# A change to a kernel

A Trainium2 kernel in Tile for eight cores. Each change is traced through the code before it is run; then its result is given, and at the end why.

## The inputs

From the reference program:

~~~python
D_MODEL = 1024
BATCH = 1
SEQ = 256
DEPTH = 2
ATTN_HEAD_DIM = 64
ATTN_HEADS = D_MODEL // 256
ATTN_V_DIM = 2 * ATTN_HEAD_DIM
ATTN_QK_WIDTH = ATTN_HEADS * 2 * ATTN_HEAD_DIM
ATTN_V_WIDTH = ATTN_HEADS * ATTN_V_DIM
Q_BLOCK = 128
ROPE_THETA = 10000.0
SSM_GROUP_CH = 16
SSM_GROUPS = D_MODEL // 32
SSM_WIDTH = SSM_GROUPS * SSM_GROUP_CH
SSM_STATE = 64
SSM_DT_MIN = 1e-3
SSM_DT_MAX = 1e-1
N_BRANCHES = 2
OFF_K = ATTN_QK_WIDTH
OFF_V = OFF_K + ATTN_QK_WIDTH
OFF_U = OFF_V + ATTN_V_WIDTH
OFF_G = OFF_U + SSM_WIDTH
IN_WIDTH = OFF_G + N_BRANCHES * D_MODEL
D_FF = 256 * ((8 * D_MODEL // 3 + 255) // 256)
N_EXPERTS = 8
TOP_K = 2
MOE_BLOCK = 256
RMS_EPS = 1e-6
kernel_name = "hybrid_diffattn_s5_moe_encoder"
~~~

The reference program's inputs, by name, type and shape, before any split over the cores:

~~~text
x: bfloat16 [1, 256, 1024]
norm_mix: bfloat16 [2, 1024]
w_in: bfloat16 [2, 1024, 4096]
attn_lambda: bfloat16 [2, 4, 64]
attn_subln: bfloat16 [2, 128]
ssm_lam_re: bfloat16 [2, 2, 32, 64]
ssm_lam_im: bfloat16 [2, 2, 32, 64]
ssm_log_dt: bfloat16 [2, 2, 32]
ssm_b_re: bfloat16 [2, 2, 32, 64, 16]
ssm_b_im: bfloat16 [2, 2, 32, 64, 16]
ssm_c_re: bfloat16 [2, 2, 32, 16, 64]
ssm_c_im: bfloat16 [2, 2, 32, 16, 64]
ssm_d: bfloat16 [2, 512]
w_glu: bfloat16 [2, 512, 512]
w_branch: bfloat16 [2, 2, 512, 1024]
w_out: bfloat16 [2, 1024, 1024]
norm_ffn: bfloat16 [2, 1024]
ffn_w1: bfloat16 [1, 1024, 2816]
ffn_w3: bfloat16 [1, 1024, 2816]
ffn_w2: bfloat16 [1, 2816, 1024]
moe_router: bfloat16 [1, 1024, 8]
moe_w1: bfloat16 [1, 8, 1024, 2816]
moe_w3: bfloat16 [1, 8, 1024, 2816]
moe_w2: bfloat16 [1, 8, 2816, 1024]
norm_final: bfloat16 [1024]
~~~

## The kernel

This version passes the check below. Parts that the changes do not touch are left out, as marked.

~~~python
import math
from collections import deque
from contextlib import ExitStack
import numpy as np
import ml_dtypes
import concourse.bass as bass
import concourse.tile as tile
from concourse import mybir
BF = mybir.dt.bfloat16
F32 = mybir.dt.float32
ALU = mybir.AluOpType
ACTF = mybir.ActivationFunctionType
AX = mybir.AxisListType
NK = 73
TWO_PI = 6.283185
MAGIC = 12582912.0
EPS = 1e-6
def input_shard_spec():
    ab = ("core_a", "core_b", "hbm")
    return {
        "x": (None, ab, None),
        "ssm_lam_re": (None, None, ab, None),
# ... lines 23 to 45 left out
        for pair in range(2):
# ... lines 47 to 67 left out
def kernel(tc, ins, outs):
    nc = tc.nc
    V, A, G, S, P = nc.vector, nc.scalar, nc.gpsimd, nc.sync, nc.tensor
# ... lines 71 to 74 left out
    RG = [list(range(8))]
    W0, W1, W2, W3 = 2, 3, 6, 8
    with ExitStack() as st:
# ... lines 78 to 86 left out
        def mmps(shape, dt=F32, name="mm"):
            return ps.tile(shape, dt, name=name, tag="mm")
        xb = wk.tile([128, 256], BF, name="xb")
        S.dma_start(out=xb[:], in_=ins["x"].rearrange("o j (fq f) -> (o j fq) f", fq=4))
        cf = cst.tile([128, cf_np.shape[1]], F32, name="cf")
        cb = cst.tile([128, 384], BF, name="cb")
        A.preload_act_table(ACTF.Exp)
        onesf = wk.tile([128, 128], F32, name="onesf")
        V.memset(onesf[:], 1.0)
        neghalf = cst.tile([128, 1], F32, name="neghalf")
        V.memset(neghalf[:], -0.5)
        wd = cst.tile([128, 512], BF, name="wd")
# ... lines 99 to 104 left out
        econ = cst.tile([128, 1], F32, name="econ")
        G.memset(econ[:], math.e)
        def gain(src, name, eng=S):
            t = cst.tile([128, 256], BF, name=name)
            ap = src.rearrange("(fq f) -> fq f", fq=4)
            apb = bass.AP(ap.tensor, ap.offset, [[0, 32], [256, 4], [1, 256]])
            return t, (lambda: eng.dma_start(out=t[:], in_=apb))
# ... lines 112 to 114 left out
        dm = pd.tile([128, 512], F32, name="dm")
        def warm(n_):
            for i_ in range(n_):
                P.matmul(dm[:], wd[:, 0:128], wd[:], start=True, stop=True)
        def smps(shape, dt=F32, name="sm"):
            return pq.tile(shape, dt, name=name, tag="sm")
        raw = []
        def load_raw(l, go, go2):
            pr = wk.tile([8, 128], BF, name=f"pr{l}")
            ld = wk.tile([4, 2], BF, name=f"ld{l}")
            dd = wk.tile([2, 32], BF, name=f"dd{l}")
            bt = wk.tile([128, 2, 4, 16], BF, name=f"bt{l}")
            ct = wk.tile([64, 2, 128], BF, name=f"ct{l}")
            raw.append((pr, ld, dd, bt, ct))
            go(S.dma_start, out=pr[0:4, :], in_=ins["ssm_lam_re"][l].rearrange("d (pair g) p -> (d pair) (g p)", g=2))
            go(S.dma_start, out=pr[4:8, :], in_=ins["ssm_lam_im"][l].rearrange("d (pair g) p -> (d pair) (g p)", g=2))
            go(S.dma_start, out=ld[:], in_=ins["ssm_log_dt"][l].rearrange("d (pair g) -> (d pair) g", g=2))
            E = A if l == 0 else S
            for ri, ncn in enumerate(("ssm_c_re", "ssm_c_im")):
                cs = ins[ncn][l].rearrange("d (pair g) h p -> g (d pair) h p", g=2)
                for g in range(2):
                    go2(E.dma_start, out=ct[:, ri, 64 * g:64 * g + 64], in_=cs[g])
            for ri, nb in enumerate(("ssm_b_re", "ssm_b_im")):
                go2(S.dma_start, out=bt[:, ri], in_=ins[nb][l].rearrange("d (pair g) p h -> (g p) (d pair) h", g=2))
            go2(E.dma_start, out=dd[:], in_=ins["ssm_d"][l].rearrange("(pair c) -> pair c", pair=2))
            go2(E.dma_start, out=lamt[l][:], in_=ins["attn_lambda"][l].partition_broadcast(128))
            if l == 0:
                go2(E.dma_start, out=subln[:], in_=ins["attn_subln"].rearrange("l e -> e l"), allow_slow_non_contiguous=True)
        lamt = [cst.tile([128, 4, 64], BF, name=f"lamt{l}") for l in range(2)]
        subln = cst.tile([128, 2], BF, name="subln")
        raw_late = []
        load_raw(0, lambda f, **k: f(**k), lambda f, **k: raw_late.append((f, k)))
        xn_r = [exb.tile([128, 8, 256], BF, name=f"xn_r{i}") for i in range(2)]
        rs_r = [exb.tile([128, 8, 256], BF, name=f"rs_r{i}") for i in range(2)]
        a_r = [exb.tile([128, 8, 128], BF, name="a_r")] * 2
        s_r = [exb.tile([128, 4, 256], BF, name="s_r")] * 2
        h_r = xn_r[1][:].rearrange("p a f -> p (a f)")
        g_r = exb.tile([128, 2], F32, name="g_r")
# ... lines 153 to 158 left out
        def exchange(dst, src, dst_tile, **pat):
            sem = sems.pop(0)
            inc = cc.remote_dma_broadcast_einops(dst, src, remote_sem=sem, **pat)
            return lambda: cc.wait_inc(sem, inc, acquire=[dst_tile[:]])
# ... lines 163 to 165 left out
        SYNC = mybir.DependencyInfo(mybir.DependencyClass.Sync, mybir.DependencyReason.DATA)
        pending = deque()
        def release(n, marker):
            for _ in range(n):
                if pending:
                    d = pending.popleft()()
                    tc.add_manual_dep(d.ins, marker.ins.name, SYNC, reason="load window")
        def defer(fn, *a, **k):
            pending.append(lambda: fn(*a, **k))
        NC1, NC2 = 256, 256 + 4 * NK + 128
        xcur = wk.tile([128, 256], F32, name="x0", tag="xcur", bufs=2)
# ... lines 177 to 179 left out
        identf, iota = cf[:, 128:256], cf[:, NC2:NC2 + 256]
        identb, tri, ones = cb[:, 0:128], cb[:, 128:256], cb[:, 256:384]
        def load_win(l, go):
            w = ovl.tile([128, 8, 704], BF, name=f"win{l}", offset=0)
            src = ins["w_in"][l].rearrange("(k p) c -> p k c", p=128)
            go[0](S.dma_start, out=w[:, :, 0:64], in_=src[:, :, bass.ds(1536 + pid * 64, 64)])
            go[1](S.dma_start, out=w[:, :, 64:192], in_=src[:, :, bass.ds(512 + head * 128, 128)])
            go[2](S.dma_start, out=w[:, :, 192:320], in_=src[:, :, bass.ds(1024 + head * 128, 128)])
            go[3](S.dma_start, out=w[:, :, 320:448], in_=src[:, :, bass.ds(head * 128, 128)])
            go[4](S.dma_start, out=w[:, :, 448:576], in_=src[:, :, bass.ds(2048 + pid * 128, 128)])
            go[5](S.dma_start, out=w[:, :, 576:704], in_=src[:, :, bass.ds(3072 + pid * 128, 128)])
            return w
        def now(f, **k):
            f(**k)
        win = [load_win(0, [now, defer, defer, defer, defer, defer]), None]
        rk = cst.tile([128, 2, 128], F32, name="ropek")
        defer(S.dma_start, out=rk[:], in_=rope_d[0:256, :].rearrange("(t p) c -> p t c", p=128))
        rq = cst.tile([128, 128], F32, name="ropeq")
        defer(S.dma_start, out=rq[:], in_=rope_d[bass.ds(half * 128 + 256, 128), :])
        def load_mix(l, go):
            def T(shape, name, o):
                return ovl.tile(shape, BF, name=f"{name}{l}", offset=11264 + o)
            wg = T([128, 4, 512], "wg", 0)
            wb0 = T([128, 4, 128], "wb0", 4096)
            wb1 = T([128, 4, 128], "wb1", 5120)
            wo = T([128, 1024], "wo", 6144)
            wgp = ovl.tile([128, 4, 4, 128], BF, name=f"wgp{l}", offset=36864)
            g4 = ins["w_glu"][l].rearrange("(R k x) n -> k R x n", k=4, x=16)
            b4 = ins["w_branch"][l, 1].rearrange("(R k x) n -> k R x n", k=4, x=16)
            for k in range(4):
                go(S.dma_start, out=wg[:, k], in_=g4[k])
            for k in range(4):
                go(S.dma_start, out=wb1[:, k], in_=b4[k])
            go(S.dma_start, out=wb0[:], in_=ins["w_branch"][l, 0].rearrange("(h e) n -> e h n", e=128))
            go(S.dma_start, out=wo[:], in_=ins["w_out"][l])
            def perm():
                for k in range(4):
                    G.tensor_copy(out=wgp[:, :, k].rearrange("p a (R x) -> p a R x", x=16),
                                  in_=wg[:].rearrange("p a (R k x) -> p a k R x", k=4, x=16)[:, :, k])
            return wgp, wb0, wb1, wo, perm
        mixw = [load_mix(0, defer), None]
        wr = cst.tile([128, 8, 8], F32, name="wr")
        wrb = wk.tile([128, 8, 8], BF, name="wrb")
        f1 = ovl.tile([128, 8, 352], BF, name="f1", offset=19456)
        f3 = ovl.tile([128, 8, 352], BF, name="f3", offset=19456 + 5632)
        f2 = ovl.tile([128, 3, 1024], BF, name="f2", offset=19456 + 11264)
        load_raw(1, defer, defer)
        for i, (nm, l) in enumerate((("norm_ffn", 0), ("norm_mix", 1))):
            t_, ld_ = gain(ins[nm][l], f"g{nm}{l}")
            (g_ffn if i == 0 else g_mix)[l] = t_
            pending.append(ld_)
        defer(S.dma_start, out=f1[:], in_=ins["ffn_w1"][0].rearrange("(k p) f -> p k f", p=128))
        defer(S.dma_start, out=f3[:], in_=ins["ffn_w3"][0].rearrange("(k p) f -> p k f", p=128))
        defer(S.dma_start, out=f2[:, 0:2], in_=ins["ffn_w2"][0, 0:256].rearrange("(k p) d -> p k d", p=128))
        defer(S.dma_start, out=f2[0:96, 2], in_=ins["ffn_w2"][0, 256:352])
        defer(S.dma_start, out=cf[:, NC2:], in_=cf_d[:, NC2:])
        defer(S.dma_start, out=cb[:, 128:384], in_=cb_d[:, 128:384])
        defer(S.dma_start, out=wrb[:], in_=ins["moe_router"][0].rearrange("(k p) e -> p k e", p=128))
        g_ffn[1], ld_ = gain(ins["norm_ffn"][1], "gffn1")
        pending.append(ld_)
        g_fin, ld_ = gain(ins["norm_final"], "gfin")
        pending.append(ld_)
        WINDOWS = dict(mixA0=31, mixB0=4, rs0=2, ag1=8, rs1=5, mixA1=11, mixB1=3, rs2=3)
        def insert(at, fn):
            tail = [pending.popleft() for _ in range(at)]
            rest = list(pending)
            pending.clear()
            pending.extend(tail)
            r = fn()
            pending.extend(rest)
            return r
        m1 = big.tile([128, 11, 8, 256], BF, name="m1", offset=0)
        m3a = big.tile([128, 5, 8, 256], BF, name="m3a", offset=45056)
        m3b = None
        mview = [ins[nm][0, 0].rearrange("(k p) (j c) -> j p k c", p=128, c=256) for nm in ("moe_w1", "moe_w3")]
        def load_m(i, j):
            t = m1[:, j] if i == 0 else (m3a[:, j] if j < 5 else m3b[:, j - 5])
            return S.dma_start(out=t, in_=mview[i][j])
        for j in range(11):
            defer(load_m, 0, j)
            defer(load_m, 1, j)
        def rstd_of(ssum_ps, n, name):
            ms = wk.tile([128, 1], F32, name="ms" + name, tag="ms", bufs=2)
            V.tensor_scalar(out=ms[:], in0=ssum_ps, scalar1=1.0 / n, scalar2=EPS, op0=ALU.mult, op1=ALU.add)
            r = wk.tile([128, 1], F32, name="rs" + name, tag="rstd", bufs=2)
            G.tensor_tensor(out=r[:], in0=ms[:], in1=neghalf[:], op=ALU.pow)
            return r
        def norm_rstd(x, name, hook=lambda i: None, w0=W0, w1=W1):
            sq = wk.tile([128, 256], F32, name="sq" + name, tag="sq", bufs=1)
            ss = wk.tile([128, 1], F32, name="ss" + name, tag="ss", bufs=2)
            A.activation(out=sq[:], in_=x[:], func=ACTF.Square, accum_out=ss[:])
            hook(0)
            warm(w0)
            pt = smps([128, 1], name="pt" + name)
            P.matmul(pt[:], blk, ss[:], start=True, stop=True)
            r = rstd_of(pt[:], 1024.0, name)
            hook(1)
            warm(w1)
            return r
        def norm_ag(x, g, dst, name, hook=lambda i: None, w0=W0, w1=W1):
            r = norm_rstd(x, name, hook, w0, w1)
            xn = wk.tile([128, 256], BF, name="xn" + name, tag="xn", bufs=2)
            V.scalar_tensor_tensor(out=xn[:], in0=x[:], scalar=r[:], in1=g[:], op0=ALU.mult, op1=ALU.mult)
            hook(2)
            pt = smps([128, 2, 32, 4], BF, name="tp" + name)
            for dd in range(2):
                P.transpose(pt[:, dd].rearrange("p j q -> p (j q)"), xn[:, dd * 128:(dd + 1) * 128], identb)
            pay = wk.tile([128, 4, 2, 32], BF, name="pay" + name, tag="pay", bufs=2)
            mk_ = V.tensor_copy(out=pay[:], in_=pt[:].rearrange("p d j q -> p q d j"))
            warm(W2)
            exchange(dst[:], pay[:].rearrange("p a b c -> p (a b c)"), dst, repeat="R p f -> S p R f")()
            return mk_
        def rs_send(psums, scale, dst, name, scale_ap=None):
            part = wk.tile([128, 2, 4, 256], BF, name="part" + name, tag="part")
            for t in range(2):
                for n in range(2):
                    o = part[:, t, 2 * n:2 * n + 2].rearrange("p a b -> p (a b)")
                    sc = scale if scale_ap is None else scale_ap[:, t:t + 1]
                    if n == 0:
                        A.activation(out=o, in_=psums[t][n], func=ACTF.Copy, scale=sc)
                    else:
                        mk_ = V.tensor_scalar(out=o, in0=psums[t][n], scalar1=sc, scalar2=None, op0=ALU.mult)
            exchange(dst[:], part[:].rearrange("p t q f -> p (t q) f"), dst,
                     rearrange="R (S q) tf f -> S (q tf) R f", sizes=dict(q=16))()
            return mk_
        def rs_pre(x, name):
            acc = smps([128, 256], name="acc" + name)
            P.matmul(acc[:], identf, x[:], start=True, stop=False)
            return acc
        def rs_recv(acc, src, name):
            for r in range(8):
                P.matmul(acc[:], identb, src[:, r], start=False, stop=(r == 7))
            xn = wk.tile([128, 256], F32, name="x" + name, tag="xcur", bufs=2)
            V.tensor_copy(out=xn[:], in_=acc[:])
            return xn, acc
        mxst = ExitStack()
        wx = mxst.enter_context(tc.sbuf_pool(name="wx", bufs=1))
        smz = wx.tile([128, 2, 4, 4, 32], BF, name="smz")
        V.memset(smz[:], 0.0)
        caz = ovl.tile([128, 2, 4, 8, 32], BF, name="caz", offset=40960)
        V.memset(caz[:], 0.0)
        zw = cst.tile([128, 128], BF, name="zw")
        V.memset(zw[:], 0.0)
        def bc(ap, shape):
            return ap.broadcast_to(shape)
        lams = [None, None]
        def pexp(o, i, shape):
            G.tensor_tensor(out=o, in0=econ[:].broadcast_to(shape) if len(shape) == 2 else econ[:].unsqueeze(2).broadcast_to(shape), in1=i, op=ALU.pow)
        def lam_prep(l):
            lam_init = 0.8 - 0.6 * math.exp(-0.3 * l)
            t = wx.tile([128, 2, 64], F32, name=f"lamp{l}", tag="lamp")
            V.tensor_tensor(out=t[:], in0=lamt[l][:, 0:4:2], in1=lamt[l][:, 1:4:2], op=ALU.mult)
            r = wx.tile([128, 2], F32, name=f"lamr{l}", tag="lamr")
            V.reduce_sum(out=r[:], in_=t[:], axis=AX.X)
            e = wx.tile([128, 2], F32, name=f"lame{l}", tag="lame")
            pexp(e[:], r[:], [128, 2])
            nl = cst.tile([128, 1], F32, name=f"nlam{l}")
            V.tensor_tensor(out=nl[:], in0=e[:, 1:2], in1=e[:, 0:1], op=ALU.subtract)
            V.tensor_scalar(out=nl[:], in0=nl[:], scalar1=-lam_init, scalar2=None, op0=ALU.add)
            lams[l] = nl
        def s5_prep(l, out, wp):
            pr, ld, dd, bt, ct = raw[l]
            n = f"s5_{l}_"
            ldx = wp.tile([4, 2, 64], BF, name=n + "ldx")
            V.tensor_copy(out=ldx[:], in_=bc(ld[:].unsqueeze(2), [4, 2, 64]))
            tp = smps([128, 16], BF, name=n + "tp")
            P.transpose(tp[:, 0:8], pr[:], identb[0:8, 0:8])
            P.transpose(tp[:, 8:12], ldx[:].rearrange("p g q -> p (g q)"), identb[0:4, 0:4])
            par = wp.tile([128, 12], F32, name=n + "par")
            V.tensor_copy(out=par[:], in_=tp[:, 0:12])
            lre, lim, ldt = par[:, 0:4], par[:, 4:8], par[:, 8:12]
            dt = wp.tile([128, 4], F32, name=n + "dt")
            A.activation(out=dt[:], in_=ldt, func=ACTF.Exp)
            yield
            nn = wp.tile([128, 4], F32, name=n + "nn")
            n2 = wp.tile([128, 4], F32, name=n + "n2")
            V.tensor_tensor(out=nn[:], in0=lre, in1=lre, op=ALU.mult)
            V.tensor_tensor(out=n2[:], in0=lim, in1=lim, op=ALU.mult)
            V.tensor_tensor(out=nn[:], in0=nn[:], in1=n2[:], op=ALU.add)
            V.reciprocal(out=nn[:], in_=nn[:])
            rt = wp.tile([128, 2, 4], F32, name=n + "rt")
            V.tensor_tensor(out=rt[:, 0], in0=lre, in1=dt[:], op=ALU.mult)
            V.scalar_tensor_tensor(out=rt[:, 1], in0=lim, scalar=1.0 / (2 * math.pi), in1=dt[:], op0=ALU.mult, op1=ALU.mult)
            mg = wp.tile([128, 4, 9], F32, name=n + "mg")
            V.tensor_tensor(out=mg[:], in0=bc(rt[:, 0].unsqueeze(2), [128, 4, 9]), in1=mult[:, :, 0:9], op=ALU.mult)
            mge = wp.tile([128, 4, 9], F32, name=n + "mge")
            A.activation(out=mge[:], in_=mg[:], func=ACTF.Exp)
            if l == 0:
                A.preload_act_table(ACTF.Sin)
            ua = wp.tile([128, 2, 4, NK], F32, name=n + "ua")
            ua_at = wp.last
            V.tensor_tensor(out=ua[:, 1], in0=bc(rt[:, 1].unsqueeze(2), [128, 4, NK]), in1=mult, op=ALU.mult)
            rr = wp.tile([128, 2, 4, NK], F32, name=n + "rr")
            yield
            V.tensor_scalar(out=ua[:, 0], in0=ua[:, 1], scalar1=0.25, scalar2=None, op0=ALU.add)
            V.tensor_scalar(out=rr[:], in0=ua[:], scalar1=MAGIC, scalar2=-MAGIC, op0=ALU.add, op1=ALU.add)
            yield
            V.tensor_tensor(out=rr[:, :, :, 0:9], in0=ua[:, :, :, 0:9], in1=rr[:, :, :, 0:9], op=ALU.subtract)
            trigs = wp.tile([128, 2, 4, 9], F32, name=n + "trig")
            A.activation(out=trigs[:], in_=rr[:, :, :, 0:9], func=ACTF.Sin, scale=TWO_PI)
            V.tensor_tensor(out=rr[:, :, :, 9:73], in0=ua[:, :, :, 9:73], in1=rr[:, :, :, 9:73], op=ALU.subtract)
            trigb = wx.tile([128, 2, 4, 64], BF, name=n + "trigb", tag="trigb")
            A.activation(out=trigb[:], in_=rr[:, :, :, 9:73], func=ACTF.Sin, scale=TWO_PI)
            A.preload_act_table(ACTF.Silu if l else ACTF.Exp)
            lrn = wp.tile([128, 2, 4], F32, name=n + "lrn")
            V.tensor_tensor(out=lrn[:, 0], in0=lre, in1=nn[:], op=ALU.mult)
            V.tensor_tensor(out=lrn[:, 1], in0=lim, in1=nn[:], op=ALU.mult)
            yield
            pw = wp.tile([128, 2, 4, 9], F32, name=n + "pw")
            for ri in range(2):
                V.tensor_tensor(out=pw[:, ri], in0=mge[:], in1=trigs[:, ri], op=ALU.mult)
            cps = smps([128, 2, 64], BF, name=n + "cps")
            for ri in range(2):
                P.transpose(cps[:, ri], ct[:, ri], identb[0:64, 0:64])
            cT = wp.tile([128, 2, 4, 16], F32, name=n + "cT")
            cv = cps[:].rearrange("p r (c h) -> p r c h", h=16)
            A.activation(out=cT[:], in_=cv, func=ACTF.Copy)
            dx = wp.tile([2, 4, 32], BF, name=n + "dx")
            V.tensor_copy(out=dx[:], in_=bc(dd[:].unsqueeze(1), [2, 4, 32]))
            tpd = smps([128, 2], BF, name=n + "tpd")
            P.transpose(tpd[:], dx[:].rearrange("p g q -> p (g q)"), identb[0:2, 0:2])
            dcol = wp.tile([128, 2], F32, name=n + "dcol")
            V.tensor_copy(out=dcol[:], in_=tpd[:])
            m2 = wp.tile([128, 4, 4, 8, 16], F32, name=n + "m2")
            def prod(eng, o, a, pwv, k0, nk):
                eng.tensor_tensor(out=o, in0=bc(a.unsqueeze(2), [128, 4, nk, 16]),
                                  in1=bc(pwv[:, :, k0:k0 + nk].unsqueeze(3), [128, 4, nk, 16]), op=ALU.mult)
            prod(G, m2[:, 0], cT[:, 0], pw[:, 0], 0, 8)
            prod(G, m2[:, 1], cT[:, 1], pw[:, 1], 0, 8)
            prod(G, m2[:, 2], cT[:, 0], pw[:, 1], 0, 8)
            prod(G, m2[:, 3], cT[:, 1], pw[:, 0], 0, 8)
            arm = wp.tile([128, 4], F32, name=n + "arm")
            V.tensor_scalar(out=arm[:], in0=pw[:, 0, :, 8], scalar1=-1.0, scalar2=None, op0=ALU.add)
            ai = pw[:, 1, :, 8]
            ww = wp.tile([128, 2, 4], F32, name=n + "ww")
            t1 = wp.tile([128, 4, 4], F32, name=n + "t1")
# ... lines 416 to 418 left out
            V.tensor_tensor(out=t1[:, 3], in0=arm[:], in1=lrn[:, 1], op=ALU.mult)
            V.tensor_tensor(out=ww[:, 0], in0=t1[:, 0], in1=t1[:, 1], op=ALU.add)
            V.tensor_tensor(out=ww[:, 1], in0=t1[:, 2], in1=t1[:, 3], op=ALU.subtract)
            yield
            wq = wp.tile([128, 2, 4, 4], F32, name=n + "wq")
            q = wp.tile([128, 4, 4, 4], F32, name=n + "q")
# ... lines 425 to 428 left out
            V.tensor_tensor(out=q[:, 3], in0=wib_, in1=pw[:, 0, :, 0:4], op=ALU.mult)
            V.tensor_tensor(out=wq[:, 0], in0=q[:, 0], in1=q[:, 1], op=ALU.subtract)
            V.tensor_tensor(out=wq[:, 1], in0=q[:, 2], in1=q[:, 3], op=ALU.add)
            yield
            m = wp.tile([128, 4, 4, 4, 16], F32, name=n + "m", at=ua_at)
            smc = wp.tile([128, 2, 4, 4, 16], BF, name=n + "smc")
            prod(V, m[:, 0], bt[:, 0], wq[:, 0], 0, 4)
            prod(V, m[:, 1], bt[:, 1], wq[:, 1], 0, 4)
            yield
            V.tensor_tensor(out=smc[:, 0], in0=m[:, 0], in1=m[:, 1], op=ALU.subtract)
            prod(V, m[:, 2], bt[:, 0], wq[:, 1], 0, 4)
            yield
            prod(V, m[:, 3], bt[:, 1], wq[:, 0], 0, 4)
            V.tensor_tensor(out=smc[:, 1], in0=m[:, 2], in1=m[:, 3], op=ALU.add)
            yield
            sm = smz
            for ri in range(2):
                for g in range(2):
                    hp = slice(64 * g, 64 * g + 64)
                    A.activation(out=sm[hp, ri, :, :, 16 * g:16 * g + 16], in_=smc[hp, ri], func=ACTF.Copy)
            sw = wx.tile([128, 2, 4, 128], BF, name=n + "sw", tag="sw")
            tps = mmps([128, 2, 4, 128], BF, name=n + "tps")
            for ri in range(2):
                for c in range(4):
                    P.transpose(tps[:, ri, c], sm[:, ri, c].rearrange("p b h -> p (b h)"), identb)
            A.activation(out=sw[:], in_=tps[:], func=ACTF.Copy)
            d0 = wx.tile([128, 4, 64], F32, name=n + "d0", tag="d0")
            rho = wp.tile([128, 2, 4], F32, name=n + "rho")
            V.tensor_tensor(out=rho[:, 0], in0=mge[:, :, 8], in1=mge[:, :, 8], op=ALU.mult)
            V.tensor_tensor(out=rho[:, 1], in0=rho[:, 0], in1=rho[:, 0], op=ALU.mult)
            V.tensor_copy(out=d0[:], in_=bc(rho[:, 1].unsqueeze(2), [128, 4, 64]))
            V.memset(d0[:, :, 0:1], 0.0)
            out.update(sw=sw, trigb=trigb, d0=d0)
            yield
            ca = caz
            lam_prep(l)
            cac = wp.tile([128, 2, 4, 8, 16], BF, name=n + "cac", at=ua_at)
            V.tensor_tensor(out=cac[:, 0], in0=m2[:, 0], in1=m2[:, 1], op=ALU.subtract)
            yield
            V.scalar_tensor_tensor(out=cac[:, 1].rearrange("p a b c -> p (a b c)"), in0=m2[:, 2].rearrange("p a b c -> p (a b c)"), scalar=-1.0,
                                   in1=m2[:, 3].rearrange("p a b c -> p (a b c)"), op0=ALU.mult, op1=ALU.subtract)
# ... lines 470 to 488 left out
            tt = wx.tile([128, 2, 4, 32], BF, name=n + "tt", tag="tt")
            tf = wp.tile([128, 2, 4, 32], F32, name=n + "tf")
# ... lines 491 to 494 left out
        class Scratch:
            def __init__(self, base, size):
                self.off, self.end = base, base + size
            def tile(self, shape, dt, name, at=None):
                nb = int(np.prod(shape[1:])) * (2 if dt == BF else 4)
                nb = (nb + 31) // 32 * 32
                if at is None:
                    at = self.off
                    self.off += nb
                    assert self.off <= self.end, (self.off, self.end)
                t = big.tile(shape, dt, name=name, offset=at)
                self.last = at
                return t
        def start_prep(l):
            s5w[l] = {}
            return s5_prep(l, s5w[l], Scratch(45056 + 5 * 4096, 6 * 4096))
        def pump(g, k):
            if g is None:
                return
            for _ in range(k):
                if next(g, 0) == 0:
                    return
        phalf = P.partition_id() % 2
        s5w = [None, None]
        gen0 = start_prep(0)
        def hook0(i):
            if i == 0:
                A.dma_start(out=cf[:, NC1:NC2], in_=cf_d[:, NC1:NC2])
                for f, k in raw_late:
                    f(**k)
                G.affine_select(out=identf, in_=onesf[:], pattern=[[-1, 128]], compare_op=ALU.is_equal, fill=0.0, base=0, channel_multiplier=1)
            else:
                pump(gen0, 1)
        mk_ag0 = norm_ag(xb, g_mix[0], xn_r[0], "mix0", hook0, 0, 0)
        pump(gen0, 5)
        V.tensor_copy(out=xcur[:], in_=xb[:])
        def mixer(l, x, mk0, gen=None):
            with tc.sbuf_pool(name=f"mx{l}", bufs=1) as wm:
                return mixer_(l, x, wm, mk0, gen)
        def mixer_(l, x, wm, mk0, gen):
            n = f"L{l}_"
            X = xn_r[2 * l]
            w = win[l]
            wg, wb0, wb1, wo = mixw[l][:4]
            sp = s5w[l]
            release(WINDOWS[f"mixA{l}"], mk0)
            def mov(k):
                return X[:, :, k * 32:(k + 1) * 32]
            xk = wk.tile([128, 8, 256], BF, name=n + "xk", tag="part")
            for t in range(2):
                V.tensor_copy(out=xk[:, :, 128 * t:128 * t + 128].rearrange("p k (r j) -> p r k j", r=4),
                              in_=X[:, 4 * t:4 * t + 4].rearrange("p r (k j) -> p r k j", k=8))
            ups = mmps([128, 2, 64], name=n + "ups")
            for pair in range(2):
                for k in range(8):
                    for b in range(4):
                        j = 3 - b
                        P.matmul(ups[32 * b:32 * b + 32, pair], w[:, k, pair * 32:(pair + 1) * 32],
                                 X[:, :, k * 32 + j:(k + 1) * 32:4], start=(k == 0), stop=(k == 7), tile_position=(0, 32 * b))
            u = wm.tile([128, 2, 64], BF, name=n + "u", tag="u")
            A.activation(out=u[:], in_=ups[:], func=ACTF.Copy)
            kv = mmps([128, 2, 256], name=n + "kv")
            for t in range(2):
                for k in range(8):
                    P.matmul(kv[:, t], xk[:, k, t * 128:(t + 1) * 128], w[:, k, 64:320], start=(k == 0), stop=(k == 7))
            pump(gen, 2)
            vv = wm.tile([128, 2, 128], BF, name=n + "vv", tag="vv")
            kq = wm.tile([128, 3, 128], BF, name=n + "kq", tag="kq")
            t1 = wm.tile([128, 3, 2, 64], BF, name=n + "rt1", tag="rt1")
            t2 = wm.tile([128, 3, 2, 64], BF, name=n + "rt2", tag="rt2")
            def rope(src, cs, o, nt):
                s4 = src.rearrange("p t (c e) -> p t c e", c=2)
                V.tensor_tensor(out=t1[:, o:o + nt], in0=s4, in1=bc(cs[:, :, 0:64].unsqueeze(2), [128, nt, 2, 64]), op=ALU.mult)
                for h in range(2):
                    V.tensor_tensor(out=t2[:, o:o + nt, :, 32 * h:32 * h + 32], in0=s4[:, :, :, 32 - 32 * h:64 - 32 * h],
                                    in1=bc(cs[:, :, 64 + 32 * h:96 + 32 * h].unsqueeze(2), [128, nt, 2, 32]), op=ALU.mult)
                V.tensor_tensor(out=kq[:, o:o + nt], in0=t1[:, o:o + nt].rearrange("p t c e -> p t (c e)"),
                                in1=t2[:, o:o + nt].rearrange("p t c e -> p t (c e)"), op=ALU.add)
            qp = mmps([128, 128], name=n + "qp")
            for k in range(8):
                P.matmul(qp[:], xk[:, k, bass.ds(phalf * 128, 128)], w[:, k, 320:448], start=(k == 0), stop=(k == 7))
            rope(kv[:, :, 0:128], rk[:], 0, 2)
            pump(gen, 1)
            A.activation(out=vv[:], in_=kv[:, :, 128:256], func=ACTF.Copy)
            rope(qp[:].unsqueeze(1), rq[:].unsqueeze(1), 2, 1)
            sps = mmps([128, 2, 2, 2, 64], name=n + "sps")
            for ri in range(2):
                for d in range(2):
                    for pair in range(2):
                        uu = u[:, pair] if d == 0 else u[:, pair, ::-1]
                        P.matmul(sps[:, ri, d, pair], sp["sw"][:, ri, d * 2 + pair], uu, start=True, stop=True)
            gp = mmps([128, 2, 256], name=n + "gp")
            def gates(g):
                for k in range(8):
                    P.matmul(gp[:, g], w[:, k, 448 + 128 * g:576 + 128 * g], mov(k), start=(k == 0), stop=(k == 7))
            gates(0)
            tp = smps([128, 3, 128], BF, name=n + "kqT")
            for i in range(3):
                P.transpose(tp[:, i], kq[:, i], identb)
            kqT = wm.tile([128, 3, 128], BF, name=n + "kqTs", tag="kqT")
            A.activation(out=kqT[:], in_=tp[:], func=ACTF.Copy)
            trigb = sp["trigb"]
            sv = sps[:].rearrange("p r d pair i -> p r (d pair) i")
            zc = wm.tile([128, 2, 4, 64], F32, name=n + "zc", tag="zc")
            zs = wm.tile([128, 2, 4, 64], F32, name=n + "zs", tag="zs")
            zi = wm.tile([128, 2, 4, 64], F32, name=n + "zi", tag="zi")
# ... lines 601 to 606 left out
            xs = wm.tile([128, 2, 4, 66], BF, name=n + "xs", tag="xs")
            G.memset(xs[:, :, :, 0:1], 0.0)
            pt = wm.tile([128, 2, 256], BF, name=n + "p", tag="p")
            mx = wm.tile([128, 2], F32, name=n + "mx", tag="mx")
            den = wm.tile([128, 2], F32, name=n + "den", tag="den")
# ... lines 612 to 627 left out
            sg = cst.tile([128, 1], F32, name=f"sg{l}")
            V.tensor_scalar(out=sg[:], in0=subln[:, l:l + 1], scalar1=1.0 - lam_init, scalar2=None, op0=ALU.mult)
            mixw[l][4]()
            z = wm.tile([128, 2, 4, 64], BF, name=n + "z", tag="z")
# ... lines 632 to 634 left out
            wT = wm.tile([128, 2, 2, 128], BF, name=n + "wT", tag="wT")
# ... lines 636 to 647 left out
            th = wm.tile([128, 2, 256], BF, name=n + "th", tag="th")
            yc = wm.tile([128, 2, 4, 64], BF, name=n + "yc", tag="yc")
            ys = wm.tile([128, 2, 4, 64], BF, name=n + "ys", tag="ys")
# ... lines 651 to 667 left out
            cl = wm.tile([128, 1], F32, name=n + "cl", tag="cl")
            V.tensor_tensor(out=cl[:], in0=den[:, 1:2], in1=nlam[:], op=ALU.mult)
            o1 = wm.tile([128, 128], F32, name=n + "o1", tag="o1")
            V.tensor_scalar(out=o1[:], in0=op[:, 1], scalar1=cl[:], scalar2=None, op0=ALU.mult)
            V.scalar_tensor_tensor(out=o1[:], in0=op[:, 0], scalar=den[:, 0:1], in1=o1[:], op0=ALU.mult, op1=ALU.add)
            osq = wm.tile([128, 128], F32, name=n + "osq", tag="osq")
            oss = wm.tile([128, 1], F32, name=n + "oss", tag="oss")
            A.activation(out=osq[:], in_=o1[:], func=ACTF.Square, accum_out=oss[:])
            sb = wm.tile([64, 64, 4], BF, name=n + "sb", tag="sb")
# ... lines 677 to 679 left out
            ab = wm.tile([128, 128], BF, name=n + "ab", tag="ab")
# ... lines 681 to 683 left out
            aT = wm.tile([128, 128], BF, name=n + "aT", tag="aT")
# ... lines 685 to 692 left out
            tg = wm.tile([128, 4, 256], BF, name=n + "tg", tag="zc")
            s2 = wm.tile([128, 4, 256], BF, name=n + "s2", tag="zs")
            ba = mmps([128, 256], name=n + "ba")
            m01 = wm.tile([128, 2, 256], F32, name=n + "m0", tag="zi")
# ... lines 697 to 713 left out
            mm = wm.tile([128, 256], BF, name=n + "mm", tag="mmg")
# ... lines 715 to 721 left out
            return rs_send(outp, 0.25, rs_r[2 * l], n + "wo")
        mk_rs0 = mixer(0, xcur, mk_ag0, gen0)
        mixw[1] = insert(5, lambda: load_mix(1, defer))
        release(WINDOWS["rs0"], mk_rs0)
        acc_ = rs_pre(xcur, "L0_mx")
        warm(2)
        gen = start_prep(1)
        pump(gen, 2)
        warm(W3)
        x1, x1p = rs_recv(acc_, rs_r[0], "L0_mx")
        fst = ExitStack()
        fp_ = fst.enter_context(tc.sbuf_pool(name="ffp", bufs=1))
        mk_ag1 = norm_ag(x1p, g_ffn[0], xn_r[1], "ffn0")
        release(WINDOWS["ag1"], mk_ag1)
        pump(gen, 3)
        X = xn_r[1]
        hm = fp_.tile([128, 3, 256], BF, name="hm")
        for f in range(3):
            fw = 128 if f < 2 else 96
            pa = mmps([128, 256], name=f"fa{f}")
            pb = mmps([128, 256], name=f"fb{f}")
            for wt_, pp in ((f1, pa), (f3, pb)):
                for k in range(8):
                    P.matmul(pp[0:fw], wt_[:, k, f * 128:f * 128 + fw], X[:, :, k * 32:(k + 1) * 32], start=(k == 0), stop=(k == 7))
            tb = fp_.tile([128, 256], BF, name=f"ftb{f}", tag="ftb", bufs=2)
            A.activation(out=tb[0:fw], in_=pa[0:fw], func=ACTF.Silu)
            V.tensor_tensor(out=hm[0:fw, f], in0=tb[0:fw], in1=pb[0:fw], op=ALU.mult)
            if f < 2:
                pump(gen, 2 + f)
        outp = [[None, None], [None, None]]
        for t in range(2):
            for nn in range(2):
                o = mmps([128, 512], name=f"f2o{t}{nn}")
                for f in range(3):
                    fw = 128 if f < 2 else 96
                    P.matmul(o[:], hm[0:fw, f, t::2], f2[0:fw, f, nn * 512:(nn + 1) * 512], start=(f == 0), stop=(f == 2))
                outp[t][nn] = o[:]
        mk_rs1 = rs_send(outp, 1.0, rs_r[1], "f2")
        A.preload_act_table(ACTF.Exp)
        release(WINDOWS["rs1"], mk_rs1)
        acc_ = rs_pre(x1, "f2")
        pump(gen, 2)
        warm(W3)
        x2, x2p = rs_recv(acc_, rs_r[1], "f2")
        fst.close()
        mk_ag2 = norm_ag(x2p, g_mix[1], xn_r[2], "mix1")
        pump(gen, 99)
        m3b = big.tile([128, 6, 8, 256], BF, name="m3b", offset=45056 + 5 * 4096)
# ... lines 770 to 775 left out
        m2w = ovl.tile([128, 4, 22, 256], BF, name="m2w", offset=0)
# ... lines 777 to 781 left out
        V.tensor_copy(out=wr[:], in_=wrb[:])
# ... lines 783 to 787 left out
        hb = wo_.tile([128, 256], BF, name="hb")
        V.scalar_tensor_tensor(out=hb[:], in0=x3p[:], scalar=r[:], in1=g_ffn[1][:], op0=ALU.mult, op1=ALU.mult)
        wh = exchange(xn_r[1][:], hb[:], xn_r[1], repeat="R (q tf) f -> S (R q) tf f", sizes=dict(q=16))
        hf = wo_.tile([128, 256], F32, name="hf")
        V.scalar_tensor_tensor(out=hf[:], in0=x3[:], scalar=r[:], in1=g_ffn[1][:], op0=ALU.mult, op1=ALU.mult)
        hT = wo_.tile([128, 4, 2, 32], F32, name="hT")
        pt = smps([128, 2, 32, 4], F32, name="hTp")
        for dd in range(2):
            P.transpose(pt[:, dd].rearrange("p j q -> p (j q)"), hf[:, dd * 128:(dd + 1) * 128], identf)
        V.tensor_copy(out=hT[:], in_=pt[:].rearrange("p d j q -> p q d j"))
# ... lines 798 to 801 left out
        lgs = wo_.tile([16, 2, 8], F32, name="lgs")
        V.tensor_copy(out=lgs[:], in_=lg[:])
        tops = wo_.tile([16, 2, 8], F32, name="tops")
        for t in range(2):
            V.max(out=tops[:, t], in_=lgs[:, t])
        msum = wo_.tile([16, 2, 1], F32, name="msum")
        V.tensor_tensor(out=msum[:], in0=tops[:, :, 0:1], in1=tops[:, :, 1:2], op=ALU.add)
        ga = wo_.tile([16, 2, 8], F32, name="ga")
        V.scalar_tensor_tensor(out=ga[:], in0=bc(msum[:], [16, 2, 8]), scalar=-0.5, in1=lgs[:], op0=ALU.mult, op1=ALU.add)
        gt = wo_.tile([16, 2, 8], F32, name="gt")
        A.activation(out=gt[:], in_=ga[:], func=ACTF.Tanh)
        gm = wo_.tile([16, 2, 8], F32, name="gm")
        V.tensor_tensor(out=gm[:], in0=lgs[:], in1=bc(tops[:, :, 1:2], [16, 2, 8]), op=ALU.is_ge)
        gg = wo_.tile([16, 2, 8], F32, name="gg")
# ... lines 816 to 820 left out
        mk = wo_.tile([128, 2], BF, name="mk")
        V.tensor_scalar(out=mk[:], in0=g_r[:], scalar1=0.0, scalar2=None, op0=ALU.is_gt)
# ... lines 823 to 828 left out
        mkf = wo_.tile([128, 2], F32, name="mkf")
        V.tensor_scalar(out=mkf[:], in0=g_r[:], scalar1=0.0, scalar2=None, op0=ALU.is_gt)
        cnti = wo_.tile([1, 2], mybir.dt.int32, name="cnti")
        V.tensor_scalar(out=cnti[0:1, 0:1], in0=pp[0:1, 2:3], scalar1=1.0, scalar2=None, op0=ALU.max)
        pos = wo_.tile([128, 3], F32, name="poss")
        V.tensor_copy(out=pos[:], in_=pp[:])
        def load_reg(i, mxv):
            rg = P.shape_register(i)
            P.move_shape([rg], [[(1, P.value_load(cnti[0:1, i:i + 1], min_val=1, max_val=mxv))]])
            return rg
        sel = wo_.tile([128, 2, 256], BF, name="sel")
        for t in range(2):
            V.tensor_scalar(out=sel[:, t], in0=iota, scalar1=pos[:, t:t + 1], scalar2=mkf[:, t:t + 1], op0=ALU.is_equal, op1=ALU.mult)
        V.tensor_scalar(out=pos[0:1, 2:3], in0=pos[0:1, 2:3], scalar1=128.0, scalar2=511.0, op0=ALU.is_gt, op1=ALU.mult)
        V.tensor_scalar(out=cnti[0:1, 1:2], in0=pos[0:1, 2:3], scalar1=1.0, scalar2=None, op0=ALU.add)
        rn = load_reg(0, 256)
        xe = wo_.tile([128, 8, 256], BF, name="xe")
# ... lines 846 to 853 left out
        selT = wo_.tile([128, 2, 2, 128], BF, name="selT")
        gs = wo_.tile([128, 2], F32, name="gs")
        he = wo_.tile([128, 22, 256], BF, name="he")
        def wsl(f, k):
            j, h = f // 2, (f % 2) * 128
            a = m1[:, j, k, h:h + 128]
            b = m3a[:, j, k, h:h + 128] if j < 5 else m3b[:, j - 5, k, h:h + 128]
            return a, b
        for f in range(22):
# ... lines 863 to 866 left out
            tb = wo_.tile([128, 256], BF, name=f"mtb{f}", tag="ftb", bufs=2)
# ... lines 868 to 877 left out
        ye = wo_.tile([128, 2, 1024], BF, name="ye")
        outp = [[None, None], [None, None]]
        def finish_db(db, yt):
            tpp = smps([128, 2, 128], BF, name=f"ytp{db}")
            for c in range(2):
                P.transpose(tpp[:, c], yt[:, c * 128:(c + 1) * 128], identb)
            if db % 2 == 0:
                V.tensor_copy(out=ye[:, :, db * 128:(db + 1) * 128], in_=tpp[:])
            else:
                A.activation(out=ye[:, :, db * 128:(db + 1) * 128], in_=tpp[:], func=ACTF.Copy)
        def combine(nn):
            for t in range(2):
                o = mmps([128, 512], name=f"mo{t}{nn}")
                for c in range(2):
                    om, ym = o[:], ye[:, c, nn * 512:(nn + 1) * 512]
                    if c == 1:
                        om, ym = om.shape_from_register(rc), ym.shape_from_register(rc)
                    P.matmul(om, selT[:, c, t], ym, start=(c == 0), stop=(c == 1))
                outp[t][nn] = o[:]
        prev = None
        for db in range(8):
# ... lines 899 to 901 left out
            yt = wo_.tile([128, 256], BF, name=f"yt{db}", tag="yt", bufs=2)
# ... lines 903 to 918 left out
        ob = wo_.tile([128, 256], BF, name="ob")
        V.scalar_tensor_tensor(out=ob[:], in0=x4p[:], scalar=r[:], in1=g_fin[:], op0=ALU.mult, op1=ALU.mult)
        exchange(o_r[:], ob[:], o_r, repeat="R p f -> S p R f")()
        S.dma_start(out=outs[0].rearrange("o (R j) (fq f) -> (o j fq) R f", R=8, fq=4), in_=o_r[:])
~~~

## The check

Each version is built for the chip and then run in the instruction-level simulator with its race detector on. The run must end, and the outputs must be finite and agree with the reference within bounds. A version can fail by a data race, a semaphore race, a deadlock, NaN or inf, wrong values, a read of memory that it has not written, or a refusal by the build. The simulator fills memory that was never written with NaN and refuses most reads of bytes that still belong to an earlier tile. Tile gives a tile its slot at its first write; tiles of one tag take their slots in the order in which the code first writes them, while other ready work may be reordered; a deadlock over slots is found when the kernel is built. The race detector takes semaphore waits and drains, with what follows from them, as order. Queue order serves between TensorE's matmuls and transposes, except in the row-tile case below; on another engine it does not order a compute instruction's write after an earlier compute instruction's read, whatever the distance. It also counts as data races, when nothing orders them, two engines on one PSUM bank and 32-partition quadrant, reads included; two matmuls from different row tiles of one tiling mode into one bank and quadrant; and two Pool instructions in which different Q7 cores both read or both write the same 16 partitions, the cores being counted from each operand's start partition. A wait on an engine's compute instruction covers its earlier compute instructions. Most reads of SBUF or PSUM bytes last written under another tensor's name are refused, padding included.

## Change 1, to the kernel above

~~~diff
--- before.py
+++ after.py
@@ -129,17 +129,16 @@
             go(S.dma_start, out=pr[0:4, :], in_=ins["ssm_lam_re"][l].rearrange("d (pair g) p -> (d pair) (g p)", g=2))
             go(S.dma_start, out=pr[4:8, :], in_=ins["ssm_lam_im"][l].rearrange("d (pair g) p -> (d pair) (g p)", g=2))
             go(S.dma_start, out=ld[:], in_=ins["ssm_log_dt"][l].rearrange("d (pair g) -> (d pair) g", g=2))
-            E = A if l == 0 else S
             for ri, ncn in enumerate(("ssm_c_re", "ssm_c_im")):
                 cs = ins[ncn][l].rearrange("d (pair g) h p -> g (d pair) h p", g=2)
                 for g in range(2):
-                    go2(E.dma_start, out=ct[:, ri, 64 * g:64 * g + 64], in_=cs[g])
+                    go2(S.dma_start, out=ct[:, ri, 64 * g:64 * g + 64], in_=cs[g])
             for ri, nb in enumerate(("ssm_b_re", "ssm_b_im")):
                 go2(S.dma_start, out=bt[:, ri], in_=ins[nb][l].rearrange("d (pair g) p h -> (g p) (d pair) h", g=2))
-            go2(E.dma_start, out=dd[:], in_=ins["ssm_d"][l].rearrange("(pair c) -> pair c", pair=2))
-            go2(E.dma_start, out=lamt[l][:], in_=ins["attn_lambda"][l].partition_broadcast(128))
+            go2(S.dma_start, out=dd[:], in_=ins["ssm_d"][l].rearrange("(pair c) -> pair c", pair=2))
+            go2(S.dma_start, out=lamt[l][:], in_=ins["attn_lambda"][l].partition_broadcast(128))
             if l == 0:
-                go2(E.dma_start, out=subln[:], in_=ins["attn_subln"].rearrange("l e -> e l"), allow_slow_non_contiguous=True)
+                go2(S.dma_start, out=subln[:], in_=ins["attn_subln"].rearrange("l e -> e l"), allow_slow_non_contiguous=True)
         lamt = [cst.tile([128, 4, 64], BF, name=f"lamt{l}") for l in range(2)]
         subln = cst.tile([128, 2], BF, name="subln")
         raw_late = []
@@ -191,7 +190,14 @@
             return w
         def now(f, **k):
             f(**k)
-        win = [load_win(0, [now, defer, defer, defer, defer, defer]), None]
+        def u_first(f, **k):
+            f(**k)
+            for f_, k_ in raw_late[:7]:
+                f_(**k_)
+            for f_, k_ in raw_late[7:]:
+                raw_defer.append((f_, k_))
+        raw_defer = []
+        win = [load_win(0, [u_first, defer, defer, defer, defer, defer]), None]
         rk = cst.tile([128, 2, 128], F32, name="ropek")
         defer(S.dma_start, out=rk[:], in_=rope_d[0:256, :].rearrange("(t p) c -> p t c", p=128))
         rq = cst.tile([128, 128], F32, name="ropeq")
@@ -217,6 +223,8 @@
                     G.tensor_copy(out=wgp[:, :, k].rearrange("p a (R x) -> p a R x", x=16),
                                   in_=wg[:].rearrange("p a (R k x) -> p a k R x", k=4, x=16)[:, :, k])
             return wgp, wb0, wb1, wo, perm
+        for f_, k_ in raw_defer:
+            defer(f_, **k_)
         mixw = [load_mix(0, defer), None]
         wr = cst.tile([128, 8, 8], F32, name="wr")
         wrb = wk.tile([128, 8, 8], BF, name="wrb")
@@ -239,7 +247,7 @@
         pending.append(ld_)
         g_fin, ld_ = gain(ins["norm_final"], "gfin")
         pending.append(ld_)
-        WINDOWS = dict(mixA0=31, mixB0=4, rs0=2, ag1=8, rs1=5, mixA1=11, mixB1=3, rs2=3)
+        WINDOWS = dict(mixA0=33, mixB0=4, rs0=2, ag1=8, rs1=5, mixA1=11, mixB1=3, rs2=3)
         def insert(at, fn):
             tail = [pending.popleft() for _ in range(at)]
             rest = list(pending)
@@ -280,10 +288,10 @@
             r = norm_rstd(x, name, hook, w0, w1)
             xn = wk.tile([128, 256], BF, name="xn" + name, tag="xn", bufs=2)
             V.scalar_tensor_tensor(out=xn[:], in0=x[:], scalar=r[:], in1=g[:], op0=ALU.mult, op1=ALU.mult)
-            hook(2)
             pt = smps([128, 2, 32, 4], BF, name="tp" + name)
             for dd in range(2):
                 P.transpose(pt[:, dd].rearrange("p j q -> p (j q)"), xn[:, dd * 128:(dd + 1) * 128], identb)
+            hook(2)
             pay = wk.tile([128, 4, 2, 32], BF, name="pay" + name, tag="pay", bufs=2)
             mk_ = V.tensor_copy(out=pay[:], in_=pt[:].rearrange("p d j q -> p q d j"))
             warm(W2)
@@ -357,6 +365,7 @@
             V.tensor_tensor(out=n2[:], in0=lim, in1=lim, op=ALU.mult)
             V.tensor_tensor(out=nn[:], in0=nn[:], in1=n2[:], op=ALU.add)
             V.reciprocal(out=nn[:], in_=nn[:])
+            yield
             rt = wp.tile([128, 2, 4], F32, name=n + "rt")
             V.tensor_tensor(out=rt[:, 0], in0=lre, in1=dt[:], op=ALU.mult)
             V.scalar_tensor_tensor(out=rt[:, 1], in0=lim, scalar=1.0 / (2 * math.pi), in1=dt[:], op0=ALU.mult, op1=ALU.mult)
@@ -378,6 +387,12 @@
             trigs = wp.tile([128, 2, 4, 9], F32, name=n + "trig")
             A.activation(out=trigs[:], in_=rr[:, :, :, 0:9], func=ACTF.Sin, scale=TWO_PI)
             V.tensor_tensor(out=rr[:, :, :, 9:73], in0=ua[:, :, :, 9:73], in1=rr[:, :, :, 9:73], op=ALU.subtract)
+            cps = smps([128, 2, 64], BF, name=n + "cps")
+            for ri in range(2):
+                P.transpose(cps[:, ri], ct[:, ri], identb[0:64, 0:64])
+            cT = wp.tile([128, 2, 4, 16], F32, name=n + "cT")
+            cv = cps[:].rearrange("p r (c h) -> p r c h", h=16)
+            A.activation(out=cT[:], in_=cv, func=ACTF.Copy)
             trigb = wx.tile([128, 2, 4, 64], BF, name=n + "trigb", tag="trigb")
             A.activation(out=trigb[:], in_=rr[:, :, :, 9:73], func=ACTF.Sin, scale=TWO_PI)
             A.preload_act_table(ACTF.Silu if l else ACTF.Exp)
@@ -388,12 +403,6 @@
             pw = wp.tile([128, 2, 4, 9], F32, name=n + "pw")
             for ri in range(2):
                 V.tensor_tensor(out=pw[:, ri], in0=mge[:], in1=trigs[:, ri], op=ALU.mult)
-            cps = smps([128, 2, 64], BF, name=n + "cps")
-            for ri in range(2):
-                P.transpose(cps[:, ri], ct[:, ri], identb[0:64, 0:64])
-            cT = wp.tile([128, 2, 4, 16], F32, name=n + "cT")
-            cv = cps[:].rearrange("p r (c h) -> p r c h", h=16)
-            A.activation(out=cT[:], in_=cv, func=ACTF.Copy)
             dx = wp.tile([2, 4, 32], BF, name=n + "dx")
             V.tensor_copy(out=dx[:], in_=bc(dd[:].unsqueeze(1), [2, 4, 32]))
             tpd = smps([128, 2], BF, name=n + "tpd")
@@ -431,27 +440,29 @@
             V.tensor_tensor(out=wq[:, 1], in0=q[:, 2], in1=q[:, 3], op=ALU.add)
             yield
             m = wp.tile([128, 4, 4, 4, 16], F32, name=n + "m", at=ua_at)
-            smc = wp.tile([128, 2, 4, 4, 16], BF, name=n + "smc")
+            sm = smz
+            def comb(ri, i, op):
+                for g in range(2):
+                    hp = slice(64 * g, 64 * g + 64)
+                    V.tensor_tensor(out=sm[hp, ri, :, :, 16 * g:16 * g + 16], in0=m[hp, i], in1=m[hp, i + 1], op=op)
             prod(V, m[:, 0], bt[:, 0], wq[:, 0], 0, 4)
             prod(V, m[:, 1], bt[:, 1], wq[:, 1], 0, 4)
             yield
-            V.tensor_tensor(out=smc[:, 0], in0=m[:, 0], in1=m[:, 1], op=ALU.subtract)
+            comb(0, 0, ALU.subtract)
             prod(V, m[:, 2], bt[:, 0], wq[:, 1], 0, 4)
             yield
             prod(V, m[:, 3], bt[:, 1], wq[:, 0], 0, 4)
-            V.tensor_tensor(out=smc[:, 1], in0=m[:, 2], in1=m[:, 3], op=ALU.add)
-            yield
-            sm = smz
+            comb(1, 2, ALU.add)
+            yield
+            sw = wx.tile([128, 2, 4, 128], BF, name=n + "sw", tag="sw")
             for ri in range(2):
-                for g in range(2):
-                    hp = slice(64 * g, 64 * g + 64)
-                    A.activation(out=sm[hp, ri, :, :, 16 * g:16 * g + 16], in_=smc[hp, ri], func=ACTF.Copy)
-            sw = wx.tile([128, 2, 4, 128], BF, name=n + "sw", tag="sw")
-            tps = mmps([128, 2, 4, 128], BF, name=n + "tps")
-            for ri in range(2):
+                tps = mmps([128, 4, 128], BF, name=n + f"tps{ri}")
                 for c in range(4):
-                    P.transpose(tps[:, ri, c], sm[:, ri, c].rearrange("p b h -> p (b h)"), identb)
-            A.activation(out=sw[:], in_=tps[:], func=ACTF.Copy)
+                    P.transpose(tps[:, c], sm[:, ri, c].rearrange("p b h -> p (b h)"), identb)
+                if ri == 0:
+                    A.activation(out=sw[:, ri], in_=tps[:], func=ACTF.Copy)
+                else:
+                    V.tensor_copy(out=sw[:, ri], in_=tps[:])
             d0 = wx.tile([128, 4, 64], F32, name=n + "d0", tag="d0")
             rho = wp.tile([128, 2, 4], F32, name=n + "rho")
             V.tensor_tensor(out=rho[:, 0], in0=mge[:, :, 8], in1=mge[:, :, 8], op=ALU.mult)
@@ -520,13 +531,11 @@
         def hook0(i):
             if i == 0:
                 A.dma_start(out=cf[:, NC1:NC2], in_=cf_d[:, NC1:NC2])
-                for f, k in raw_late:
-                    f(**k)
                 G.affine_select(out=identf, in_=onesf[:], pattern=[[-1, 128]], compare_op=ALU.is_equal, fill=0.0, base=0, channel_multiplier=1)
             else:
                 pump(gen0, 1)
         mk_ag0 = norm_ag(xb, g_mix[0], xn_r[0], "mix0", hook0, 0, 0)
-        pump(gen0, 5)
+        pump(gen0, 8)
         V.tensor_copy(out=xcur[:], in_=xb[:])
         def mixer(l, x, mk0, gen=None):
             with tc.sbuf_pool(name=f"mx{l}", bufs=1) as wm:
@@ -553,11 +562,19 @@
                                  X[:, :, k * 32 + j:(k + 1) * 32:4], start=(k == 0), stop=(k == 7), tile_position=(0, 32 * b))
             u = wm.tile([128, 2, 64], BF, name=n + "u", tag="u")
             A.activation(out=u[:], in_=ups[:], func=ACTF.Copy)
+            pump(gen, 1)
+            if gen is not None:
+                warm(4)
+            sps = mmps([128, 2, 2, 2, 64], name=n + "sps")
+            for ri in range(2):
+                for d in range(2):
+                    for pair in range(2):
+                        uu = u[:, pair] if d == 0 else u[:, pair, ::-1]
+                        P.matmul(sps[:, ri, d, pair], sp["sw"][:, ri, d * 2 + pair], uu, start=True, stop=True)
             kv = mmps([128, 2, 256], name=n + "kv")
             for t in range(2):
                 for k in range(8):
                     P.matmul(kv[:, t], xk[:, k, t * 128:(t + 1) * 128], w[:, k, 64:320], start=(k == 0), stop=(k == 7))
-            pump(gen, 2)
             vv = wm.tile([128, 2, 128], BF, name=n + "vv", tag="vv")
             kq = wm.tile([128, 3, 128], BF, name=n + "kq", tag="kq")
             t1 = wm.tile([128, 3, 2, 64], BF, name=n + "rt1", tag="rt1")
@@ -574,15 +591,8 @@
             for k in range(8):
                 P.matmul(qp[:], xk[:, k, bass.ds(phalf * 128, 128)], w[:, k, 320:448], start=(k == 0), stop=(k == 7))
             rope(kv[:, :, 0:128], rk[:], 0, 2)
-            pump(gen, 1)
             A.activation(out=vv[:], in_=kv[:, :, 128:256], func=ACTF.Copy)
             rope(qp[:].unsqueeze(1), rq[:].unsqueeze(1), 2, 1)
-            sps = mmps([128, 2, 2, 2, 64], name=n + "sps")
-            for ri in range(2):
-                for d in range(2):
-                    for pair in range(2):
-                        uu = u[:, pair] if d == 0 else u[:, pair, ::-1]
-                        P.matmul(sps[:, ri, d, pair], sp["sw"][:, ri, d * 2 + pair], uu, start=True, stop=True)
             gp = mmps([128, 2, 256], name=n + "gp")
             def gates(g):
                 for k in range(8):
@@ -733,7 +743,7 @@
         fp_ = fst.enter_context(tc.sbuf_pool(name="ffp", bufs=1))
         mk_ag1 = norm_ag(x1p, g_ffn[0], xn_r[1], "ffn0")
         release(WINDOWS["ag1"], mk_ag1)
-        pump(gen, 3)
+        pump(gen, 4)
         X = xn_r[1]
         hm = fp_.tile([128, 3, 256], BF, name="hm")
         for f in range(3):
@@ -747,7 +757,7 @@
             A.activation(out=tb[0:fw], in_=pa[0:fw], func=ACTF.Silu)
             V.tensor_tensor(out=hm[0:fw, f], in0=tb[0:fw], in1=pb[0:fw], op=ALU.mult)
             if f < 2:
-                pump(gen, 2 + f)
+                pump(gen, 2)
         outp = [[None, None], [None, None]]
         for t in range(2):
             for nn in range(2):
~~~

### Trace

1. The diff in order.
 - `load_raw`: the A-queue loads of `ct`, `dd`, `lamt[0]`, `subln` move to S.
 - `u_first`: after the first `w_in` slice, runs `raw_late[:7]` and sends the rest to `raw_defer`, which is deferred before `load_mix(0)`.
 - `mixA0`: 31 to 33.
 - `norm_ag`: `hook(2)` moves after the two transposes into `pt` (tag "sm").
 - `s5_prep`: one more `yield`; `cps`/`cT` move earlier; `smc` goes and `comb` writes `smz` directly; `tps` becomes two "mm" tiles, `sw` being filled by A and V.
 - `hook0` loses the raw loads; `pump(gen0, 5)` becomes 8.
 - `mixer_`: `pump(gen, 1)`, `warm(4)` and `sps` move before `kv`; the later pumps go.
 - FFN: pumps 3 becomes 4, and 2+3 becomes 2+2.

2. Who fills the raw tiles? `load_raw(0, ...)` appends in this order: `ct` four times, `bt` twice, `dd`, `lamt[0]`, `subln`: nine entries. `raw_late[:7]` covers indices 0 to 6, so `ct`, `bt`, `dd` all load. Entries 7 and 8 go to `raw_defer`. `load_raw(0)` runs above `load_win(0, ...)`, so the list is full, and `raw_defer = []` precedes the call. All seven are traced before `gen0` starts, so `cps` (reads `ct`), `dx` (reads `dd`) and the `bt` products follow their writers.

3. Are the two deferred loads traced before their readers? They are released by `release(WINDOWS["mixA0"], mk0)` at the top of `mixer_`. `subln` is read by the `sg` line, below that. `lamt[0]` is read by `lam_prep`, after the yield behind `out.update`; step 5 counts the pumps for it. The keyword dictionaries pass through `defer(fn, *a, **k)` with a fresh closure per call, so late binding of `f_`, `k_` does no harm.

4. Window count. Old queue: five `win`, `rk`, `rq` = 7; `load_mix` 4+4+1+1 = 10, so 17; `load_raw(1)` 3+4+2+1+1 = 11, so 28; two gains, 30; `f1`, 31. New: 7+2 = 9, 19, 30, 32, and `f1` is 33. The first window still ends on `f1`. `mixB0=4` then takes `f3`, two `f2` parts and one more load as before, and `insert(5, ...)` meets the same queue. No load slips past a reader.

 Could the manual dependency on `mk_ag0` make a cycle? `mk_ag0` reads `pt`, which comes from `xb`, `g_mix[0]` and the norm. The V work in hooks 1 and 2 needs only `pr` and `ld`, loaded at once. Nothing before the marker needs `lamt` or `subln`. There is no cycle.

5. Generator steps for layer 0. Yields now: y1 after `dt`, y2 after `reciprocal`, y3 after `rr` is made, y4 after the MAGIC rounding, y5 after `lrn`, y6 after `ww`, y7 after `wq`, y8 after two products, y9 after the third product, y10 after `comb(1, 2, ...)`, y11 after `out.update`. Hooks 1 and 2 give y1 and y2; `pump(gen0, 8)` gives y3 to y10. In `mixer_`, `pump(gen, 1)` gives y11, so `sp["sw"]` exists when `sps` is traced just after. The old code reached the same point by 2+5+2+1 = 10 of 10 yields. Later pumps in left-out lines start from the same state, and `lam_prep` lies past y11, hence after the release of step 3.

6. Layer 1. `pump(gen, 2)`: y1, y2. `pump(gen, 4)`: y3 to y6. The FFN pumps: y7, y8, then y9, y10. After `rs_send`, `pump(gen, 2)`: y11 and one more. `pump(gen, 99)` finishes. The layer 1 call is left out; all of `s5w[1]` is ready before the next printed work. `mixer`'s default `gen=None` makes `pump` return at once and skips `warm`.

7. `hook(2)` after the transposes: does it take an "sm" slot between `pt`'s writes and its read? For `hook0` it runs y1 to y2, which is `nn`, `n2` and the reciprocal on V only, thanks to the new yield. Other callers shown use the empty hook. The first-write order in "sm" stays `ptmix0`, `tp`, `tpmix0`, `cps`, `tpd`. That closes the slot question.

8. `cps`/`cT` moved: scratch order becomes `ua`, `rr`, `trig`, `cT`, `lrn`, `pw`. Does `m` at `ua_at` still cover only dead bytes? `ua` is 2·4·73·4 = 2336 bytes and `rr` follows with 2336: 4672 bytes. `m` is 4·4·4·16·4 = 4096, inside them. The last reads of `rr` are the two Sin activations, traced before `m`. `cac` at the same place is 2048 bytes, first written after `comb(1, 2, ...)` has read `m`. Removing `smc` shrinks the scratch by 1024 bytes.

9. `comb`: `sm[hp, ri, :, :, 16g:16g+16]` is [64,4,4,16]; `m[hp, i]` is [64,4,4,16]. Both inputs start at partition 0 or 64 together, so the Trainium skill's hang for inputs starting in different quadrants does not apply. The calls are `m0-m1` into `ri=0` and `m2+m3` into `ri=1`, the same arithmetic and BF16 rounding as before. Is `m[:, 1]` written before `comb(0, ...)`? Yes, both products precede y8; `m[:, 2]` and `m[:, 3]` precede `comb(1, ...)`. The off-blocks of `smz` stay zero from the memset, for layer 1 too since the same blocks are rewritten. Layer 1's write after layer 0's transposes is one tile's tracked access history.

10. `tps{ri}`: [128,4,128] BF is 1024 bytes, padded to a bank, so A's read of `tps0` and PE's write of `tps1` are on different banks. V may read BF16 PSUM; the Trainium skill's PSUM page allows any read dtype at element alignment. `sw[:, 0]` and `sw[:, 1]` are both filled before `sps`.

11. "mm" slots, whose count is left out. First writes in layer 0: `ups`, `tps0`, `tps1`, `sps`, `kv`, `qp`, `gp`. `ups` frees after `u`; `tps0` and `tps1` after their copies; these need no later PE result. `kv` and `qp` free after `rope` and `vv`; `sps` after V work on `sv`. Long-lived together: `sps`, `kv`, `qp`, `gp`, the same four as before. `sps` needs `u` and `sw` only, so PE order has no loop. In layer 1, `tps0`/`tps1` follow the four `f2o` tiles, whose readers are the `part` copies in `rs_send`, already traced. No wait points forward on the printed lines.

12. `warm(4)` writes `dm`, a tile of its own, from `wd`. `sps` uses eight disjoint 64-column outputs with start and stop both set in one 2048-byte bank; nothing accumulates across them, so clearing the bits costs nothing.

13. Weighing: every moved read has its writer ahead of it, the pump totals meet the same generator points, the window totals match, and no slot cycle appears. The riskiest new access is the early `sp["sw"]` read by `sps`, closed by `pump(gen0, 8)` plus `pump(gen, 1)` reaching `out.update`. Residual doubt lies in the unseen "mm" buffer count. The forecast is a pass.

Verdict before the run: it passes the check (chance of passing: 88 in 100).

### Result

The version passed the check.

## Why change 1 passed

A near version read memory that it had not written, or went out of bounds:

~~~text
concourse.bass_interp.WorkerFailure: Worker process crashed during simulation: 1 (exit code 1), 2 (exit code 1), 3 (exit code 1), 4 (exit code 1), 5 (exit code 1), 6 (exit code 1), 7 (exit code 1), 8 (exit code 1)
Worker 1 raised RuntimeError: Attempt to read data for sbuf tensor dd0_144 (id: 19) accessed memory that's uninitialized
(The other workers' errors are in this exception's `raised`, and on stderr.)
~~~

From that version to this one:

~~~diff
--- before.py
+++ after.py
@@ -193,7 +193,7 @@
         def u_first(f, **k):
             f(**k)
-            for f_, k_ in raw_late[:6]:
+            for f_, k_ in raw_late[:7]:
                 f_(**k_)
-            for f_, k_ in raw_late[6:]:
+            for f_, k_ in raw_late[7:]:
                 raw_defer.append((f_, k_))
         raw_defer = []
@@ -248,5 +248,5 @@
         g_fin, ld_ = gain(ins["norm_final"], "gfin")
         pending.append(ld_)
-        WINDOWS = dict(mixA0=34, mixB0=4, rs0=2, ag1=8, rs1=5, mixA1=11, mixB1=3, rs2=3)
+        WINDOWS = dict(mixA0=33, mixB0=4, rs0=2, ag1=8, rs1=5, mixA1=11, mixB1=3, rs2=3)
         def insert(at, fn):
             tail = [pending.popleft() for _ in range(at)]
~~~

The delicate place is the split of `raw_late`. For layer 0, `load_raw` collects nine loads: four `ct`, two `bt`, `dd`, `lamt[0]`, `subln`. `u_first` issues the first seven at once; `raw_defer` sends only `lamt[0]` and `subln` to the queue, from which `release(WINDOWS["mixA0"], mk0)` takes both inside `mixer_`.

The reader `V.tensor_copy(out=dx[:], in_=bc(dd[:].unsqueeze(1), [2, 4, 32]))` stands in the generator segment after the `lrn` yield. `pump(gen0, 8)` traces it before `mixer` is called. So `dd` must be loaded in the early group, and `for f_, k_ in raw_late[:7]` does that.

The near version cut at `[:6]`. `dd` became the first deferred load, traced after its reader, so the read had no earlier write to depend on. The message names `dd0_144` as uninitialized, which fits that read. The deciding rule, that a read takes only what earlier code wrote, follows from the trace order in the code and from the message. `lamt[0]` may wait, because `lam_prep` comes after the yield behind `out.update`, and `mixer_` releases the window before its `pump(gen, 1)` reaches that yield.

The window fell from 34 to 33 because one deferred load fewer precedes `f1`; both counts end the first window on `f1`.

On a chip. No chip run of this version is shown, and a pass in the simulator leaves that open.

The trace in hindsight. Step 2 decided it: it counted nine entries, put `dd` at index 6 inside `raw_late[:7]`, and set that load ahead of `dx`. Steps 3 and 5 completed it for `lamt[0]`, and `subln` by the printed `sg` line. The last step called the `sp["sw"]` read the riskiest; the near version failed at the read of `dd` instead, a place step 2 had already closed. The window count (33), the eleven yields up to `out.update` and the byte sums recount correctly. Step 11 rested on the "mm" buffer count, which is left out; the pass settles that the build found no slot deadlock.

To carry over. When initial loads are split by a list index into immediate and deferred ones, list the entries in order and check that each deferred load is released, in trace order, before the generator segment that reads it.
